# A change to a kernel

A Trainium2 kernel in Tile. Each change is traced through the code before it is run; then its result is given, and at the end why.

## The inputs

From the reference program:

~~~python
D_MODEL = 1024
BATCH = 1
SEQ = 2048
DEPTH = 1
DEC_BATCH = 8
DEC_SEQ = 8
PAST_LEN = 4096
PAGE_SIZE = 128
HEAD_DIM = 64
ATT_HEADS = (D_MODEL // 2) // HEAD_DIM
ATT_KV_HEADS = ATT_HEADS // 4
ATT_GROUP = ATT_HEADS // ATT_KV_HEADS
WINDOW = 128
ATT_BLOCK = WINDOW
ROPE_THETA = 10000.0
GLA_HEADS = 4
GLA_DK = (D_MODEL // 4) // GLA_HEADS
GLA_DV = (D_MODEL // 2) // GLA_HEADS
GLA_RANK = 16
GLA_GATE_TEMP = 16.0
GLA_CHUNK = 16
D_FF = 4 * D_MODEL
ATT_WIDTH = ATT_HEADS * HEAD_DIM
KV_WIDTH = ATT_KV_HEADS * HEAD_DIM
GLA_KW = GLA_HEADS * GLA_DK
GLA_VW = GLA_HEADS * GLA_DV
MIX_WIDTH = ATT_WIDTH + GLA_VW
IN_WIDTH = ATT_WIDTH + 2 * KV_WIDTH + 2 * GLA_KW + 2 * GLA_VW + GLA_RANK
EPS = 1e-6
kernel_name = "hymba_swa_sink_gla_sandwich_step"
_drawn_inputs = setup_inputs
def setup_inputs(seed: int = 0) -> dict:
    key = jax.random.key(seed)
    ks = jax.random.split(key, 20)
    nrm = jax.random.normal
    f32 = jnp.float32
    return {
        "x_prompt": nrm(ks[0], (BATCH, SEQ, D_MODEL), f32),
        "x_sample": nrm(ks[1], (DEC_BATCH, DEC_SEQ, D_MODEL), f32),
        "cache_k": nrm(ks[2], (DEPTH, DEC_BATCH, WINDOW, ATT_KV_HEADS, HEAD_DIM), f32),
        "cache_v": nrm(ks[3], (DEPTH, DEC_BATCH, WINDOW, ATT_KV_HEADS, HEAD_DIM), f32),
        "state_gla": nrm(ks[4], (DEPTH, DEC_BATCH, GLA_HEADS, GLA_DK, GLA_DV), f32),
        "w_in": nrm(ks[5], (DEPTH, D_MODEL, IN_WIDTH), f32) * D_MODEL ** -0.5,
        "w_gk2": nrm(ks[6], (DEPTH, GLA_RANK, GLA_KW), f32) * GLA_RANK ** -0.5,
        "b_gk": 0.02 * nrm(ks[7], (DEPTH, GLA_KW), f32),
        "g_gla": 1.0 + 0.05 * nrm(ks[8], (DEPTH, GLA_DV), f32),
        "sinks": 0.5 * nrm(ks[9], (DEPTH, ATT_HEADS), f32),
        "w_out": nrm(ks[10], (DEPTH, MIX_WIDTH, D_MODEL), f32) * MIX_WIDTH ** -0.5,
        "g_mix_pre": 1.0 + 0.05 * nrm(ks[11], (DEPTH, D_MODEL), f32),
        "g_mix_post": 1.0 + 0.05 * nrm(ks[12], (DEPTH, D_MODEL), f32),
        "g_ffn_pre": 1.0 + 0.05 * nrm(ks[13], (DEPTH, D_MODEL), f32),
        "g_ffn_post": 1.0 + 0.05 * nrm(ks[14], (DEPTH, D_MODEL), f32),
        "w_up": nrm(ks[15], (DEPTH, D_MODEL, D_FF), f32) * D_MODEL ** -0.5,
        "w_down": nrm(ks[16], (DEPTH, D_FF, D_MODEL), f32) * D_FF ** -0.5,
    }
def setup_inputs(seed=0):
    import zlib
    import numpy as np
    out = dict(_drawn_inputs(seed))
    spreads = {}
    factors = {'b_gk': 6.329, 'sinks': 8.0}
    for name, (base, spread) in spreads.items():
        noise = np.random.default_rng([zlib.crc32(name.encode()), seed]).standard_normal(out[name].shape)
        drawn = base * np.exp(spread * noise) if base else spread * noise
        out[name] = jnp.asarray(drawn.astype(out[name].dtype))
    for name, factor in factors.items():
        out[name] = (out[name] * factor).astype(out[name].dtype)
    return out
~~~

## The kernel

This version passes the check below. Parts that the changes do not touch are left out, as marked.

~~~python
from collections import deque
from contextlib import ExitStack
from itertools import chain, cycle, islice
import numpy as np
import concourse.bass as bass
import concourse.tile as tile
from concourse import mybir
from concourse.masks import make_identity
from concourse._compat import with_exitstack
F32 = mybir.dt.float32
F32R = mybir.dt.float32r
U8 = mybir.dt.uint8
AF = mybir.ActivationFunctionType
ALU = mybir.AluOpType
AX = mybir.AxisListType
PSUM = bass.MemoryType.PSUM
DRAM = bass.MemoryType.DRAM
P = 128
D = 1024
KT = D // P
T = 2048
NB = T // P
DB, DT = 8, 8
NS = DB * DT
W = 128
HD = 64
PAST = 4096
DFF = 4096
EPS = 1e-6
NTOK = T + NS
NTILE = NB + 1
A_W = 768
A_N = 384
G_W = 1552
G_N = 388
LEVELS = (64, 32, 16, 8, 4, 2, 1)
NL = len(LEVELS)
S_LEVELS = (4, 2, 1)
SL = len(S_LEVELS)
FC = 256
NFC = DFF // FC
HALVES = (((0, 512), (512, 512)), ((1024, 384), (1408, 384), (1792, 320)))
HALF0 = 8
G_EARLY, G_LATE = (3, 0), (1, 2)
A_FILL, A_LEAD, A_SPLIT = (10, 2), 12, (0, 2, 3)
G_FIRST = (0, 1)
G_NEXT = (NB, *range(2, NB))
G_ORDER = (0, 1, 3, 2)
G_FILL = (10, 6, 19, 16, 9, 4, 9, 8, 2)
WO_PARTS = ((), (0, 1, 2), (3, 4, 5), (6, 7))
B_ORDER = tuple(range(HALF0, NTILE)) + tuple(range(HALF0))
# ... lines 52 to 54 left out
    same = (k // seg) == (t // seg)
# ... lines 56 to 69 left out
def _constants():
    f32 = np.float32
    inv = (10000.0 ** (-np.arange(HD // 2) / (HD // 2))).astype(f32)
    pos = np.concatenate([np.arange(T), PAST + np.tile(np.arange(DT), DB), np.zeros(NTILE * P - NTOK)])
# ... lines 74 to 76 left out
    rope = np.ascontiguousarray(tab.reshape(NTILE, P, 2, HD))
# ... lines 78 to 88 left out
    onehot = (np.arange(NS)[:, None] // DT == np.arange(DB)[None, :]).astype(f32)
    rest = [msk.reshape(P, -1), slev, ssuf, smsk.reshape(NS, -1), onehot]
    rest = np.concatenate([np.pad(a, ((0, P - len(a)), (0, 0))) for a in rest], 1)
    sel = (np.arange(4)[:, None] == j[None, :]).astype(f32)
    return {
# ... lines 94 to 96 left out
        "c_dec": np.concatenate([lev, suf], 1),
        "c_rest": rest,
        "c_smask": smask,
    }
def f32(ap):
    return ap.bitcast(F32)
class InOrder:
    def __init__(self, tc, engine):
        self.tc, self.engine, self.last = tc, engine, None
    def __getattr__(self, name):
        call = getattr(self.engine, name)
        def queued(*a, **k):
            ins = call(*a, **k)
            if self.last is not None:
                how = mybir.DependencyInfo(mybir.DependencyClass.NoSync, mybir.DependencyReason.DATA)
                self.tc.add_manual_dep(ins.ins, self.last, how, reason="in order")
            self.last = ins.ins.name
            return ins
        return queued
@with_exitstack
def hybrid_step_kernel(ctx: ExitStack, tc: tile.TileContext, I, O):
# ... lines 118 to 127 left out
    def rows(i):
        return min(P, NTOK - i * P)
    def x_rows(i):
        return xp[i * P : (i + 1) * P, :] if i < NB else xs
    def y_rows(i):
        return yp[i * P : (i + 1) * P, :] if i < NB else ys
    te, ac, dv = (InOrder(tc, engine) for engine in (nc.tensor, nc.scalar, nc.vector))
    def open_pool(name, side="left"):
        return tc.alloc_tile_pool(name=name, bufs=1, side=side, reuse_waits="tile")
    def bank(shape, kind, name):
        return ps.tile(shape, F32, tag=kind, name=name, bufs=1 if kind in "de" else 2)
    turns = {"aabb": 0, "cdce": 0}
    def next_bank(kinds, name):
        turns[kinds] += 1
        return bank([P, 512], kinds[(turns[kinds] - 1) % len(kinds)], name)
    ps = ctx.enter_context(tc.tile_pool(name="ps", bufs=1, space=PSUM))
    cpool = ctx.enter_context(tc.tile_pool(name="cpool", bufs=1))
    dpool = ctx.enter_context(tc.tile_pool(name="dpool", bufs=1, space=DRAM))
    mix_d = [dpool.tile([P, KT, rows(i)], F32, name=f"mix_d{i}") for i in range(NTILE)]
    xt_d = [dpool.tile([P, 2, KT, rows(i)], F32, name=f"xt_d{i}") for i in range(NTILE)]
    xn_d = [dpool.tile([P, 2, KT, rows(i)], F32, name=f"xn_d{i}") if i >= HALF0 else None for i in range(NTILE)]
    new_d = {name: dpool.tile([NS, P], F32, name=f"new_{name}") for name in "kv"}
    x1_d = [dpool.tile([rows(i), D], F32, name=f"x1_d{i}") for i in range(NTILE)]
    ident = cpool.tile([P, P], F32, name="ident")
    make_identity(nc, ident)
    half = cpool.tile([P, 1], F32, name="half")
    nc.vector.memset(half, -0.5)
    rstd_all = cpool.tile([P, NTILE], F32, name="rstd_all")
    def bcast(pool, src, n, name):
        t = pool.tile([P, n], F32, name=name)
        nc.sync.dma_start(t, src.partition_broadcast(P))
        return t
    def rsqrt_mean(pool, out, ssq, n, m, c=1, vector=nc.vector):
        v = pool.tile([P, c], F32, tag="rs_v", name="rs_v", bufs=4)
        vector.tensor_scalar(v[:n], ssq, 1.0 / m, EPS, op0=ALU.mult, op1=ALU.add)
        e = half[:n] if c == 1 else half[:n].to_broadcast([n, c])
        nc.gpsimd.tensor_tensor(out, v[:n], e, op=ALU.pow)
    def split_copy(hi, lo, src):
        nc.scalar.activation(hi, src, AF.Copy)
        nc.vector.tensor_tensor(lo, src, f32(hi), op=ALU.subtract)
    def split_gained(wh, wl, raw, k):
        g = gcol[:, k : k + 1]
        ac.activation(wh, raw, AF.Copy, scale=g)
        dv.scalar_tensor_tensor(wl, raw, g, f32(wh), op0=ALU.mult, op1=ALU.subtract)
    def load_raw(stg, k, c0, n, name, tag="w_raw", bufs=2):
        raw = stg.tile([P, n], F32, tag=tag, name=f"{name}_raw{k}", bufs=bufs)
        nc.sync.dma_start(raw, w_in[k * P : (k + 1) * P, c0 : c0 + n])
        return raw
    def three(ps, lh, ll, rh, rl, first, last, engine=nc.tensor):
        engine.matmul(ps, lh, rh, start=first, stop=False)
        engine.matmul(ps, lh, rl, start=False, stop=False)
        engine.matmul(ps, ll, rh, start=False, stop=last)
    gcol = cpool.tile([P, KT], F32, name="gcol")
    with nc.allow_non_contiguous_dma(reason="a column of gains"):
        nc.sync.dma_start(gcol, I["g_mix_pre"][0].rearrange("(k p) -> p k", p=P))
    gw = {}
    def open_gw(chunks):
        p_ = open_pool(f"g_w{chunks[0]}", "right")
        for c in chunks:
            gw[c] = (p_, *(p_.tile([P, KT, G_N], F32R, tag=f"w{c}{u}", name=f"wg{c}_{u}") for u in range(2)))
        return p_
    def load_gw(c, k, *stage):
        return c, k, load_raw(sp, k, A_W + c * G_N, G_N, f"wg{c}", *stage)
    def split_gw(c, k, raw):
        nc.gpsimd.tensor_tensor(raw, raw, gcol[:, k : k + 1].to_broadcast([P, G_N]), op=ALU.mult)
        ac.activation(gw[c][1][:, k, :], raw, AF.Copy)
        nc.gpsimd.tensor_tensor(gw[c][2][:, k, :], raw, f32(gw[c][1][:, k, :]), op=ALU.subtract)
    w_pools = [open_gw(G_EARLY)]
    wa_pool = open_pool("wa", "right")
    wh = wa_pool.tile([P, KT, A_W], F32R, name="wa_hi")
    wl = wa_pool.tile([P, KT, A_W], F32R, name="wa_lo")
    gp_pool = open_pool("gp")
    kp = open_pool("consts")
    sp = open_pool("a_s")
    gxTs, ropes, xs_in, xTs, proj, qks, rots, heads, vals = {}, {}, {}, {}, {}, {}, {}, {}, {}
    stores = []
    stages = [("s", 3), ("ph", 2), ("pl", 2), ("qh", 2), ("ql", 2), ("mo", 2), ("qk", 2), ("tb", 1)]
    stages = [t for t in stages for _ in range(t[1])]
    def load_x(i):
        xs_in[i] = x = sp.tile([P, D], F32, tag="x", name=f"x_{i}", bufs=2)
        nc.sync.dma_start(x[: rows(i)], x_rows(i))
        ropes[i] = sp.tile([P, 2, HD], F32, tag="rope", name=f"rope_{i}", bufs=4)
        nc.sync.dma_start(ropes[i], I["c_rope"][i])
    def x_half(i, h, kind="d"):
        n = rows(i)
        if h == 0:
            xTs[i] = [sp.tile([P, KT, P], F32R, tag=t, name=f"{t}_{i}", bufs=2) for t in ("xh", "xl")]
        kk = slice(h * 4, h * 4 + 4)
        pt = bank([P, 4, P], kind, f"xT_{i}_{h}")
        for k in range(4):
            te.transpose(pt[:, k, :n], xs_in[i][:n, (h * 4 + k) * P : (h * 4 + k + 1) * P], ident[:n, :n])
        hi, lo = (t[:, kk, :n] for t in xTs[i])
        return (
            lambda: ac.activation(hi, pt[:, :, :n], AF.Copy),
            lambda: dv.tensor_tensor(lo, pt[:, :, :n], f32(hi), op=ALU.subtract),
        )
    def x_norm(i):
        n = rows(i)
        for u in range(2):
            stores.append((xt_d[i][:, u], f32(xTs[i][u][:, :, :n])))
        junk = sp.tile([P, D], mybir.dt.bfloat16, tag="s", name=f"junk_{i}", bufs=3)
        ssq = sp.tile([P, 1], F32, tag="ssq", name=f"ssq_{i}", bufs=2)
        ac.activation(junk[:n], xs_in[i][:n], AF.Square, accum_out=ssq[:n])
        return lambda: rsqrt_mean(sp, rstd_all[:n, i : i + 1], ssq[:n], n, D, vector=dv)
    def store():
        for dst, src in stores:
            nc.sync.dma_start(dst, src)
        stores.clear()
    def project(i, c, kind="a"):
        n = rows(i)
        xh, xl = xTs[i]
        p_ = bank([P, 512], kind, f"proj_{i}_{c}")
        proj[i, c] = p_
        cc = slice(c * A_N, (c + 1) * A_N)
        for k in range(KT):
            for u, (x, w) in enumerate(((xh, wh), (xh, wl), (xl, wh))):
                te.matmul(
                    p_[:n, :A_N], x[:, k, :n], w[:, k, cc], start=k + u == 0, stop=k == KT - 1 and u == 2
                )
                yield
    def scaled(out, i, src):
        ac.activation(out, src, AF.Copy, scale=rstd_all[: rows(i), i : i + 1])
    def take_first(i):
        n = rows(i)
        qks[i] = sp.tile([P, 10, HD], F32, tag="qk", name=f"qk_{i}", bufs=2)
        scaled(qks[i].rearrange("p h d -> p (h d)")[:n, :A_N], i, proj.pop((i, 0))[:n, :A_N])
    def take_rest(i):
        n = rows(i)
        p_ = proj.pop((i, 1))
        w = 640 - A_N
        scaled(qks[i].rearrange("p h d -> p (h d)")[:n, A_N:640], i, p_[:n, :w])
        vps = p_[:n, w:A_N]
        if i == NB:
            vals[i] = vn = sp.tile([NS, P], F32, name="vn")
            scaled(vn, i, vps)
            return lambda: None
        vh = sp.tile([P, P], F32R, tag="vh", name=f"vh_{i}", bufs=4)
        vl = sp.tile([P, P], F32R, tag="vl", name=f"vl_{i}", bufs=4)
        scaled(vh, i, vps)
        if i == NB - 1:
            vo = sp.tile([P, P], F32, tag="kc", name="vo", bufs=1)
            scaled(vo, i, vps)
            stores.append((O["v_win_prompt"][0, 0].rearrange("w h d -> w (h d)"), vo))
        vals[i] = vh, vl
        rs = rstd_all[:n, i : i + 1]
        return lambda: dv.scalar_tensor_tensor(vl, vps, rs, f32(vh), op0=ALU.mult, op1=ALU.subtract)
    def rotate(i):
        n = rows(i)
        qk, rope = qks.pop(i), ropes.pop(i)
        tb = sp.tile([P, 10, HD], F32, tag="tb", name=f"tb_{i}", bufs=1)
        for hf in range(2):
            sin = rope[:n, 1, hf * 32 : hf * 32 + 32].unsqueeze(1).to_broadcast([n, 10, 32])
            nc.gpsimd.tensor_tensor(
                tb[:n, :, hf * 32 : hf * 32 + 32], qk[:n, :, 32 - hf * 32 : 64 - hf * 32], sin, op=ALU.mult
            )
            if hf == 0:
                yield
        cos = rope[:n, 0, :].unsqueeze(1).to_broadcast([n, 10, HD])
        dv.tensor_tensor(qk[:n], qk[:n], cos, op=ALU.mult)
        yield
        rots[i] = rot = sp.tile([P, 5, 2, HD], F32, tag="rot", name=f"rot_{i}", bufs=1)
        dv.tensor_tensor(
            rot[:n, 0:4].rearrange("p j r d -> p r j d"),
            qk[:n, 0:8].rearrange("p (r j) d -> p r j d", r=2),
            tb[:n, 0:8].rearrange("p (r j) d -> p r j d", r=2),
            op=ALU.add,
        )
        nc.gpsimd.tensor_tensor(rot[:n, 4], qk[:n, 8:10], tb[:n, 8:10], op=ALU.add)
        yield
    def heads_T(i):
        n, rot = rows(i), rots.pop(i)
        if i == NB - 1:
            stores.append((O["k_win_prompt"][0, 0].rearrange("w h d -> w (h d)"), rot[:, 4].rearrange("p r d -> p (r d)")))
        if i == NB:
            for name, new in (("k", rot[:, 4].rearrange("p r d -> p (r d)")), ("v", vals[i])):
                stores.append((new_d[name], new[:NS]))
        pq = bank([P, 4, P], "d", f"pq_{i}")
        for j in range(4):
            te.transpose(pq[:, j, :n], rot[:n, j].rearrange("p r d -> p (r d)"), ident[:n, :n])
        pk = bank([P, P], "b", f"pk_{i}")
        te.transpose(pk[:, :n], rot[:n, 4].rearrange("p r d -> p (r d)"), ident[:n, :n])
        yield
        if i == NB:
            qs = sp.tile([P, DB, 4, DT], F32, name="qs")
            ac.activation(qs, pq[:, :, :NS].rearrange("p j (b t) -> p b j t", b=DB), AF.Copy, scale=0.125)
            kns = sp.tile([P, NS], F32, name="kns")
            ac.activation(kns, pk[:, :NS], AF.Copy)
            heads[i] = qs, kns
            yield
            yield
            return
        qh = sp.tile([P, 4, P], F32R, tag="qh", name=f"qh_{i}", bufs=2)
        ql = sp.tile([P, 4, P], F32R, tag="ql", name=f"ql_{i}", bufs=2)
        ac.activation(qh, pq, AF.Copy, scale=-0.125)
        kh = sp.tile([P, 2, P], F32R, tag="kh", name=f"kh_{i}", bufs=2)
        kl = sp.tile([P, 2, P], F32R, tag="kl", name=f"kl_{i}", bufs=2)
        ac.activation(kh[:, 1, :], pk, AF.Copy)
        if i > 0:
            kh0, kl0 = heads[i - 1][2:]
            ac.activation(kh[:, 0, :], f32(kh0[:, 1, :]), AF.Copy)
        yield
        dv.scalar_tensor_tensor(ql, pq, -0.125, f32(qh), op0=ALU.mult, op1=ALU.subtract)
        dv.tensor_tensor(kl[:, 1, :], pk, f32(kh[:, 1, :]), op=ALU.subtract)
        if i > 0:
            dv.tensor_copy(kl[:, 0, :], f32(kl0[:, 1, :]))
        heads[i] = qh, ql, kh, kl
        yield
    def unit(i, r, jj, mo):
        qh, ql, kh, kl = heads[i]
        vs = [vals[i - 1], vals[i]] if i > 0 else [vals[i]]
        nkt = len(vs)
# ... lines 339 to 343 left out
        s = sp.tile([P, 2, nk + 1], F32, tag="s", name=f"s_{u_}", bufs=3)
        nc.gpsimd.tensor_copy(s[:, :, nk : nk + 1], sink[:, h0 : h0 + 2].unsqueeze(2))
        sc = bank([P, 2, nk], "b", f"sc_{u_}")
        for u in range(2):
            j = jj * 2 + u
            te.matmul(sc[:, u, :], qh[rr, j, :], khf[rr], start=True, stop=False)
            te.matmul(sc[:, u, :], qh[rr, j, :], klf[rr], start=False, stop=False)
            te.matmul(sc[:, u, :], ql[rr, j, :], khf[rr], start=False, stop=True)
        yield
        m = sp.tile([P, 2], F32, tag="m", name=f"m_{u_}", bufs=3)
        for u in range(2):
            dv.tensor_tensor_reduce(
                s[:, u, :nk], sc[:, u, :], amask[:, 2 * P - nk :], scale=1.0,
                scalar=sink[:, h0 + u : h0 + u + 1], op0=ALU.add, op1=ALU.min, accum_out=m[:, u : u + 1],
            )
        yield
        den = sp.tile([P, 2], F32, tag="den", name=f"den_{u_}", bufs=3)
        for u in range(2):
            ac.activation(
                s[:, u, :], s[:, u, :], AF.Exp, scale=-1.0, bias=m[:, u : u + 1], accum_out=den[:, u : u + 1]
            )
        yield
        dv.reciprocal(den, den)
        for u in range(2):
            dv.tensor_scalar(s[:, u, :nk], s[:, u, :nk], den[:, u : u + 1], None, op0=ALU.mult)
        yield
        pT = bank([P, nkt, 2, P], "c", f"pT_{u_}")
# ... lines 371 to 374 left out
        ph = sp.tile([P, nkt, 2 * P], F32R, tag="ph", name=f"ph_{u_}", bufs=2)
        pl = sp.tile([P, nkt, 2 * P], F32R, tag="pl", name=f"pl_{u_}", bufs=2)
        pf = pT.rearrange("p k u q -> p k (u q)")
        ac.activation(ph, pf, AF.Copy)
        yield
        dv.tensor_tensor(pl, pf, f32(ph), op=ALU.subtract)
        yield
        av = bank([P, 2 * P], "e", f"av_{u_}")
        for kt, (vh, vl) in enumerate(vs):
            te.matmul(av, vh, ph[:, kt], start=kt == 0, stop=False)
            te.matmul(av, vh, pl[:, kt], start=False, stop=False)
            te.matmul(av, vl, ph[:, kt], start=False, stop=kt == nkt - 1)
        yield
        ac.activation(mo[rr, jj * 2 : jj * 2 + 2].rearrange("p j q -> p (j q)"), av[rr], AF.Copy)
        if (r, jj) == (1, 1):
            stores.append((mix_d[i][:, 0:4, :], mo))
        yield
    def sample_unit(c, r, cached, kcs, mo):
        qs, kns = heads[NB]
        rr = slice(r * HD, (r + 1) * HD)
        if r == 0:
            pc = bank([P, 4, P], "d", f"pc_{c}")
            for b in range(4):
                te.transpose(pc[:, b, :], cached["k", c][:, b, :], ident)
            kcs[c] = sp.tile([P, 4, P], F32, tag="kc", name=f"kc_{c}", bufs=1)
            dv.tensor_copy(kcs[c], pc)
        kc = kcs[c]
        yield
        sc = bank([P, W + NS], "b", f"ssc_{r}_{c}")
        for b4 in range(4):
            b = c * 4 + b4
            lq = qs[rr, b].rearrange("p j t -> p (j t)")
            o_ = slice(b4 * 32, b4 * 32 + 32)
            te.matmul(sc[o_, :W], lq, kc[rr, b4, :], start=True, stop=True)
            te.matmul(sc[o_, W:], lq, kns[rr, :], start=True, stop=True)
        s = sp.tile([P, W + NS], F32, tag="ss", name=f"ss_{r}_{c}", bufs=2)
        m = sp.tile([P, 1], F32, tag="sm", name=f"sm_{r}_{c}", bufs=2)
        yield
        dv.tensor_tensor_reduce(
            s, sc, smask[:, c, :], scale=1.0, scalar=sinkp[:, r : r + 1], op0=ALU.add, op1=ALU.max, accum_out=m
        )
        neg = sp.tile([P, 1], F32, tag="sneg", name=f"sneg_{r}_{c}", bufs=2)
        dv.tensor_scalar(neg, m, -1.0, None, op0=ALU.mult)
        es = sp.tile([P, 1], F32, tag="ses", name=f"ses_{r}_{c}", bufs=2)
        den = sp.tile([P, 1], F32, tag="sden", name=f"sden_{r}_{c}", bufs=2)
        ac.activation(es, sinkp[:, r : r + 1], AF.Exp, bias=neg)
        ac.activation(s, s, AF.Exp, bias=neg, accum_out=den)
        yield
        dv.tensor_tensor(den, den, es, op=ALU.add)
        dv.reciprocal(den, den)
        dv.tensor_scalar(s, s, den, None, op0=ALU.mult)
        yield
        pt = bank([P, 2, P], "c", f"spt_{r}_{c}")
# ... lines 428 to 430 left out
        pc = sp.tile([P, 2, P], F32, tag="spc", name=f"spc_{r}_{c}", bufs=2)
        dv.tensor_copy(pc[:, 0, :], pt[:, 0, :])
        dv.tensor_copy(pc[:NS, 1, :], pt[:NS, 1, :])
        yield
        av = bank([P, P], "e", f"sav_{r}_{c}")
        te.matmul(av, vals[NB], pc[:NS, 1, :], start=True, stop=False)
        for b4 in range(4):
            o_ = slice(b4 * 32, b4 * 32 + 32)
            te.matmul(av[:, o_], cached["v", c][:, b4, :], pc[:, 0, o_], start=False, stop=b4 == 3)
        yield
        dv.tensor_copy(
            mo[rr, :, c * 32 : c * 32 + 32].rearrange("p j (b t) -> p b j t", b=4),
            av[rr].rearrange("p (b j t) -> p b j t", b=4, j=4),
        )
        if (c, r) == (1, 1):
            stores.append((mix_d[NB][:, 0:4, :], mo))
        yield
    def load_T(i, xT):
        for u in range(2):
            nc.sync.dma_start(f32(xT[u][:, :, : rows(i)]), xt_d[i][:, u])
        return xT
    gps, projected = {}, set()
    def projecting(i, xT, chunks, act=nc.scalar):
        n = rows(i)
        for c in chunks:
            p_ = bank([P, 512], "a", f"gproj_{i}_{c}")
            _, wh, wl = gw[c]
            for k in range(KT):
                for u, (x, w) in enumerate(((xT[0], wh), (xT[0], wl), (xT[1], wh))):
# ... lines 460 to 463 left out
            if i not in gps:
                gps[i] = gp_pool.tile([P, G_W], F32, tag="gp", name=f"gp_{i}", bufs=2)
            act.activation(
                gps[i][:n, c * G_N : (c + 1) * G_N], p_[:n, :G_N], AF.Copy, scale=rstd_all[:n, i : i + 1]
            )
            projected.add((i, c))
    def load_cache(name, c):
        t = sp.tile([P, 4, P], F32, tag=f"cache_{name}", name=f"c{name}_{c}", bufs=1)
        nc.sync.dma_start(t, I[f"cache_{name}"][0, c * 4 : c * 4 + 4].rearrange("b w h d -> w b (h d)"))
        return t
    def load_consts():
        raw = [gp_pool.tile([P, G_W], F32, tag="gp", name=f"c_raw{u}", bufs=2) for u in range(2)]
        nc.sync.dma_start(raw[0][:, : (NL + 2) * P], I["c_dec"])
        nc.sync.dma_start(raw[1][:, : I["c_rest"].shape[1]], I["c_rest"])
        dec = kp.tile([P, (NL + 2) * P], F32R, name="c_dec")
        nc.vector.tensor_copy(dec, raw[0][:, : (NL + 2) * P])
        at = [0]
        def part(n, shape, dtype):
            t = kp.tile([n, *shape], dtype, name=f"c_{at[0]}")
            w = int(np.prod(shape))
            src = raw[1][:n, at[0] : at[0] + w]
            nc.vector.tensor_copy(t.rearrange("p a b -> p (a b)") if len(shape) > 1 else t, src)
            at[0] += w
            return t
# ... lines 488 to 492 left out
        dmsk = kp.tile([P, P], U8, name="dmsk")
        nc.vector.tensor_copy(dmsk, ident)
        wgk = kp.tile([17, 256], F32, name="wgk")
# ... lines 496 to 499 left out
    amask = sp.tile([P, 2 * P], F32, name="amask")
    smask = sp.tile([P, 2, W + NS], F32, name="smask")
    sinkp = sp.tile([P, 2], F32, name="sinkp")
    def run(products, n=None):
        deque(products if n is None else islice(products, n), 0)
    def start():
        nonlocal sink
        raws = {}
        def raw(c, k):
            tag, bufs = stages[(c * KT + k) % len(stages)]
            raws[c, k] = load_raw(sp, k, c * A_N, A_N, f"wa{c}", tag, bufs)
        def split(c, k):
            cc = slice(c * A_N, (c + 1) * A_N)
            split_gained(wh[:, k, cc], wl[:, k, cc], raws[c, k], k)
        def split_x(i, h, kind="d"):
            for part in x_half(i, h, kind):
                part()
        load_x(0)
        for k in range(4):
            raw(0, k)
        load_x(1)
        for k in range(4, KT):
            raw(0, k)
        first = [project(i, 0) for i in range(2)]
        split_x(0, 0, "c")
        for k in range(2):
            split(0, k)
        split_x(0, 1, "c")
        for k in range(2, 4):
            split(0, k)
        run(first[0], 6)
        split_x(1, 0)
        for k in range(4, 6):
            split(0, k)
        run(first[0], 6)
        split_x(1, 1, "e")
        for k in range(6, KT):
            split(0, k)
        norms = [x_norm(i) for i in range(2)]
        run(first[0])
        run(first[1], 12)
        for k in range(KT):
            raw(1, k)
            split(1, k)
            if k == 3:
                for norm in norms:
                    norm()
                take_first(0)
        run(first[1])
        nc.sync.dma_start(amask, I["c_amask"])
        sink = bcast(sp, I["sinks"][0], 8, "sink")
        dv.tensor_scalar(sink, sink, -1.0, None, op0=ALU.mult)
        sel = sp.tile([4, P], F32, tag="kc", name="sel", bufs=1)
        nc.sync.dma_start(sel, I["c_sel"])
        sinkj = sp.tile([4, 2], F32, name="sinkj")
        with nc.allow_non_contiguous_dma(reason="a few sinks"):
            nc.sync.dma_start(sinkj, I["sinks"][0].rearrange("(r j) -> j r", r=2))
        load_x(2)
        run(project(0, 1, "b"))
        second = project(1, 1, "b")
        take_first(1)
        rest = take_rest(0)
        run(second, 4)
        x2 = x_half(2, 0)
        x2[0]()
        turn = rotate(0)
        next(turn)
        next(turn)
        x2[1]()
        rest()
        run(second, 8)
        x2 = x_half(2, 1)
        x2[0]()
        run(turn)
        x2[1]()
        norm = x_norm(2)
        load_x(3)
        store()
        run(second)
        run(heads_T(0))
        norm()
        take_rest(1)()
        pj = bank([P, 2], "e", "pj")
        te.matmul(pj, sel, sinkj, start=True, stop=True)
        ac.activation(sinkp, pj, AF.Copy)
        run(fill, A_LEAD)
    def split_some(n):
        for _ in range(min(n, len(weights))):
            c, k, raw, stage = weights.popleft()
            split_gw(c, k, raw)
            if stage and late:
                weights.append((*load_gw(*late.popleft(), *stage), stage))
    early, late = (deque((c, k) for c in cs for k in range(KT)) for cs in (G_EARLY, G_LATE))
    weights = deque()
    fill = chain.from_iterable(project(i, c) for i in range(2, NTILE) for c in range(2))
    sink = None
    start()
    behind = iter(())
    kcs, cached = {}, {}
    def units():
        for i in range(NB):
            mo = sp.tile([P, 4, P], F32, tag="mo", name=f"mo_{i}", bufs=2)
            for u in range(4):
                yield unit(i, u // 2, u % 2, mo)
        mo = sp.tile([P, 4, NS], F32, name="mo_s")
        for c in range(2):
            for r in range(2):
                yield sample_unit(c, r, cached, kcs, mo)
    queue = units()
    now = next(queue)
    next(now)
    for i in range(NB):
        if i + 4 < NTILE:
            load_x(i + 4)
        if i == NB - 1:
            wa_pool.release()
            w_pools.append(open_gw(G_LATE))
            for n in range(4):
                stage = ("w_raw", 2) if n % 2 else ("x", 2)
# ... lines 619 to 628 left out
        if i >= NB - 2:
            t = i - NB + 2
            gxTs[t] = load_T(t, [sp.tile([P, KT, P], F32R, tag=x, name=f"g{x}_{t}", bufs=2) for x in ("xh", "xl")])
            fill = chain(fill, projecting(t, gxTs[t], G_EARLY, ac))
        new = i + 3 < NTILE
        turn = rotate(i + 1)
        for u in range(4):
            ahead = next(queue)
            next(now)
            next(behind, None)
            next(now)
            if u == 1 and i + 2 < NTILE:
                take_first(i + 2)
            elif u == 3 and i + 2 < NTILE:
                rest = take_rest(i + 2)
            if u == 2 and new:
                norm = x_norm(i + 3)
            run(fill, A_FILL[0])
            next(behind, None)
            next(behind, None)
            if u < 2 and new:
                hi, lo = x_half(i + 3, u)
                hi()
            elif u == 2:
                steps = heads_T(i + 1)
                next(steps)
                next(steps)
            run(fill, A_FILL[1])
            if u < 2:
                next(turn)
            elif u == 3:
                next(steps)
# ... lines 661 to 665 left out
            if u == 1:
                next(turn)
            elif u == 3:
                if new:
                    norm()
                if i + 2 < NTILE:
                    rest()
            if u in A_SPLIT or i == NB - 1:
                split_some(1)
            next(now)
            behind, now = now, ahead
    store()
    fill = chain(fill, *(projecting(t, gxTs[t], G_LATE, ac) for t in G_FIRST))
    for n in range(4):
        ahead = next(queue, None)
        next(now)
        next(behind)
        if n == 0:
            cached["k", 1] = load_cache("k", 1)
        run(fill, 10)
        next(now)
        next(behind)
        next(behind)
        if n == 2:
            cached["v", 1] = load_cache("v", 1)
        split_some(4)
        run(fill, 14)
        next(now)
        if ahead:
            next(ahead)
        next(now)
        behind, now = now, ahead
    split_some(16)
    run(behind)
    store()
    run(fill)
    for name in "kv":
        win = O[f"{name}_win_sample"][0].rearrange("b w h d -> b w (h d)")
        nc.sync.dma_start(win[:, : W - DT], I[f"cache_{name}"][0][:, DT:].rearrange("b w h d -> b w (h d)"))
        nc.sync.dma_start(win[:, W - DT :], new_d[name].rearrange("(b t) d -> b t d", b=DB))
    sp.release()
    sp = open_pool("g_s")
    def places(name, shape, n=1, kind=F32):
        return cycle([sp.tile(shape, kind, name=f"{name}{u}") for u in range(n)])
    S = [sp.tile([P, 2, 2 * P], F32, name=f"S{u}") for u in range(2)]
    glrT = [sp.tile([32, P], F32, name=f"glrT{u}") for u in range(2)]
    AT = sp.tile([P, 4, P], F32, name="AT")
    kds = places("kd", [P, 256], 2)
    ogs, mos = places("og", [P, 4, P]), places("mo", [P, 4, P])
    XK = sp.tile([P, 2, NL, P], F32, name="XK")
    XQ = sp.tile([P, 2, NL, 2, P // 2], F32, name="XQ")
    sgs, prs = places("sg", [P, 512]), places("pr", [P, 256])
    qds = places("qd", [P, 2, P], 2)
    decs = places("dec", [P, 2, NL + 1, P])
    qks = places("qk", [P, 2, 2, P], 2)
    zts, lhs, lls = places("zt", [P, 256], 2), places("lh", [P, 256], 2, F32R), places("ll", [P, 256], 2, F32R)
    def x_place(name, shape=(P, KT, P), kind=F32R):
        return [sp.tile(list(shape), kind, tag=f"gx{u}", name=f"gx{u}_{name}", bufs=2) for u in range(2)]
    x_first = x_place(G_NEXT[0])
    gp_s = sp.tile([P, G_W], F32, name="gp_s")
    s0_place = sp.tile([P, DB, P], F32, name="s0")
    s_dec = sp.tile([P, 2, SL + 1, NS], F32, name="s_dec")
    s_kd = sp.tile([NS, 256], F32, name="s_kd")
    s_xk = sp.tile([P, 2, SL, NS], F32, name="s_xk")
    s_xq = sp.tile([P, 2, SL, 2, NS // 2], F32, name="s_xq")
    s_qd = sp.tile([P, 2, 2, NS], F32, name="s_qd")
    s_at = sp.tile([NS, 4, NS], F32, name="s_at")
    s_oT = sp.tile([P, 4, NS], F32, name="s_oT")
    s_qk = sp.tile([P, 2, 2, NS], F32, name="s_qk")
    s_sg = sp.tile([NS, 512], F32, name="s_sg")
    s_kx = sp.tile([NS, 2, P], F32, name="s_kx")
    for u in range(2):
        nc.vector.memset(glrT[u], 1.0)
        nc.vector.memset(S[u], 0.0)
    nc.gpsimd.memset(XQ, 0.0)
    nc.gpsimd.memset(XK, 0.0)
    nc.gpsimd.memset(AT, 0.0)
    for t in (s_xk, s_xq, s_qd, s_at):
        nc.gpsimd.memset(t, 0.0)
    def decays(i, gp, n, kind="d"):
        assert {(i, c) for c in range(4)} <= projected or i < NB
        gt = glrT[i % 2]
        pg = bank([P, P], kind, f"pg_{i}")
        te.transpose(pg[:16, :n], gp[:n, 1536:1552], ident[:n, :n])
        nc.scalar.activation(gt[:16, :n], pg[:16, :n], AF.Copy)
        yield G_FILL[1], True
        z = bank([P, 256], kind, f"z_{i}")
        te.matmul(z[:n], gt[:17, :n], wgk, start=True, stop=True)
        t = next(zts)
# ... lines 755 to 762 left out
    def gate(i, gp, n):
        gr = gp[:n, 1024:1536]
        t = next(sgs) if n == P else s_sg
        nc.scalar.activation(t[:n], gr, AF.Abs)
        nc.scalar.activation(t[:n], t[:n], AF.Exp, scale=-1.0)
        nc.scalar.activation(t[:n], t[:n], AF.Ln, bias=1.0)
        nc.vector.scalar_tensor_tensor(t[:n], gr, 0.0, t[:n], op0=ALU.min, op1=ALU.subtract)
        nc.scalar.activation(t[:n], t[:n], AF.Exp)
        nc.gpsimd.tensor_tensor(t[:n], t[:n], gr, op=ALU.mult)
        t4 = t[:n].rearrange("p (h d) -> p h d", h=4)
        nc.gpsimd.tensor_tensor(t4, t4, ggla[:n].unsqueeze(1).to_broadcast([n, 4, P]), op=ALU.mult)
        return t
    def qk_T(i, gp, n, kind="d"):
        pt = bank([P, 2, 2, n], kind, f"gqk_{i}")
        for g in range(2):
            for a in range(2):
                src = gp[:n, (1 - a) * 256 + g * P : (1 - a) * 256 + (g + 1) * P]
                te.transpose(pt[:, g, a, :], src, ident[:n, :n])
        qk = next(qks) if n == P else s_qk
        nc.vector.tensor_copy(qk[:, :, 0, :], pt[:, :, 0, :])
        nc.scalar.activation(qk[:, :, 1, :], pt[:, :, 1, :], AF.Copy, scale=0.125)
        return qk
    def halves(t, b):
        v = t.rearrange("p g (m s b) -> p s g m b", s=2, b=b)
        return v[:, 0], v[:, 1]
    def leveled(xk, xq, dec, qk, l, b, n):
        dl, dr = halves(dec[:, :, l, :], b)
        nc.vector.tensor_tensor(halves(xk[:, :, l, :n], b)[0], dl, halves(qk[:, :, 0, :], b)[0], op=ALU.mult)
        qr = halves(qk[:, :, 1, :], b)[1]
        for r in range(2):
            rr = slice(r * HD, (r + 1) * HD)
            nc.vector.tensor_tensor(
                xq[rr, :, l, r, : n // 2].rearrange("p g (m b) -> p g m b", b=b), dr[rr], qr[rr], op=ALU.mult
            )
    def put_level(at, gm, mk, b, n):
        dst = halves(at, b)[1]
        m = mk.rearrange("p (m b) -> p m b", b=b).unsqueeze(1).to_broadcast([n, 4, n // (2 * b), b])
        nc.vector.copy_predicated(dst, m, gm.rearrange("p h (m b) -> p h m b", b=b))
    def put_diagonal(i, at, gp, n):
        pr = next(prs)
        nc.vector.scalar_tensor_tensor(pr[:n], gp[:n, 0:256], 0.125, gp[:n, 256:512], op0=ALU.mult, op1=ALU.mult)
        dg = sp.tile([P, 4], F32, tag="dg", name=f"dg_{i}", bufs=2)
        nc.vector.tensor_reduce(dg[:n], pr[:n].rearrange("p (h d) -> p h d", h=4), op=ALU.add, axis=AX.X)
        nc.vector.copy_predicated(
            at, dmsk[:n, :n].unsqueeze(1).to_broadcast([n, 4, n]), dg[:n].unsqueeze(2).to_broadcast([n, 4, n])
        )
    def finish_out(i, og_src, sg, n, kind):
        ssq = sp.tile([P, 4], F32, tag="ossq", name=f"ossq_{i}", bufs=2)
        junk = sp.tile([P, P], mybir.dt.bfloat16, tag="ojunk", name=f"ojunk_{i}", bufs=1)
        for h in range(4):
            nc.scalar.activation(junk[:n], og_src(h), AF.Square, accum_out=ssq[:n, h : h + 1])
        rs = sp.tile([P, 4], F32, tag="ors", name=f"ors_{i}", bufs=2)
# ... lines 815 to 821 left out
        yield G_FILL[3], True
        pt = bank([P, 4, P], kind, f"ogT_{i}")
        for h in range(4):
            te.transpose(pt[:, h, :n], og[:n, h, :], ident[:n, :n])
# ... lines 826 to 829 left out
        else:
            mo = next(mos)
            nc.scalar.activation(mo[:, :, :n], pt[:, :, :n], AF.Copy)
            nc.sync.dma_start(mix_d[i][:, 4:8, :], mo[:, :, :n])
    def prelude(i, gp, og=iter(())):
        assert {(i, 0), (i, 1)} <= projected
        next(og, None)
        qk = qk_T(i, gp, P)
        yield G_FILL[0], True
        assert (i, 3) in projected
        lh, ll = yield from decays(i, gp, P)
        deque(og, 0)
        pre[i] = lh, ll, qk
        yield G_FILL[2], True
    def gla(i, gp):
        lh, ll, qk = pre.pop(i)
        dec = next(decs)
        decf = dec.rearrange("p g l t -> p g (l t)")
# ... lines 848 to 861 left out
        ex = nc.scalar.activation(kd, e_, AF.Exp, scale=1.0 / 16)
        nc.gpsimd.tensor_tensor(kd, kd, gp[:, 256:512], op=ALU.mult)
        with tc.issue_after(ex.ins):
            sg = gate(i, gp, P)
        at = AT
        put_diagonal(i, at, gp, P)
        for l, b in enumerate(LEVELS):
            leveled(XK, XQ, dec, qk, l, b, P)
        qd = next(qds)
        nc.vector.tensor_tensor(qd, qk[:, :, 1, :], dec[:, :, NL, :], op=ALU.mult)
        for l0 in range(0, NL, 2):
            yield G_FILL[6], True
# ... lines 874 to 914 left out
    def gla_sample(gp):
# ... lines 916 to 922 left out
        yield
        qk = qk_T(i, gp, NS, "b")
        yield
        for g in range(2):
# ... lines 927 to 985 left out
    def load_mix(i):
        n = rows(i)
        p_, c = gw[G_ORDER[0]][0], G_ORDER[0]
        m = p_.tile([P, 3, KT, P], F32R, tag=f"w{c}{i % 2}", name=f"mt_{i}")
        ks = KT // 2 if i == NB - 1 else KT
        nc.sync.dma_start(f32(m[:, 0, :ks, :n]), mix_d[i][:, :ks])
        split_copy(m[:, 1, :ks, :n], m[:, 2, :ks, :n], f32(m[:, 0, :ks, :n]))
        parts = [[m[:, u, k, :n] for k in range(ks)] for u in (1, 2)]
        if i == NB - 1:
            for t, late in zip(parts, late_mix):
                t.extend(late[:, h, :] for h in range(4))
        return parts
    def out_projecting(te, i, banks):
        n = rows(i)
        mh, ml = mixes.pop(i, None) or load_mix(i)
        for c in range(2):
            p_ = next_bank("aabb", f"out_{i}_{c}")
            cc = slice(c * 512, (c + 1) * 512)
            for k in range(KT):
                for u, (x, w) in enumerate(((mh, wo[k][0]), (mh, wo[k][1]), (ml, wo[k][0]))):
                    te.matmul(p_[:n], x[k], w[:, cc], start=k + u == 0, stop=k == KT - 1 and u == 2)
                    yield
            banks.append(p_)
    def out_proj(i):
        banks = []
        for _ in out_projecting(nc.tensor, i, banks):
            pass
        return banks
    def load_wo(ks, c):
        parts = [gw[c][0].tile([P, 3, D], F32R, tag=f"w{c}{u}", name=f"wo{u}_{c}") for u in range(2)]
# ... lines 1016 to 1030 left out
        for i, after in zip(G_NEXT, (*G_NEXT[1:], None)):
# ... lines 1032 to 1048 left out
        for i, after in zip(B_ORDER, B_ORDER[2:4]):
# ... lines 1050 to 1056 left out
    fill = products()
# ... lines 1058 to 1075 left out
    hT = [hp.tile([P, KT * (NTOK - HALF0 * P)], F32R, name=f"hT{u}") for u in range(2)]
    f_pre = open_pool("f_pre")
    sp = open_pool("o_s")
    gpost = bcast(sp, I["g_mix_post"][0], D, "gpost")
    gpre = bcast(sp, I["g_ffn_pre"][0], D, "gpre")
    def block_T(u, b0, bn, t0):
        return hT[u][:, (b0 - t0) * KT : (b0 - t0 + bn) * KT].rearrange("p (k t) -> p k t", k=KT)
    def load_x(i):
        x = sp.tile([P, D], F32, tag="x", name=f"bx_{i}", bufs=2)
        return x, nc.sync.dma_start(x[: rows(i)], x_rows(i))
# ... lines 1086 to 1090 left out
    def residual(i, banks):
        n = rows(i)
        x = res_x.pop(i, None) or load_x(i)[0]
        ssq = sp.tile([P, 5], F32, tag="ssq", name=f"bssq_{i}", bufs=2)
        junk = sp.tile([P, D], mybir.dt.bfloat16, tag="junk", name=f"bjunk_{i}", bufs=1)
# ... lines 1096 to 1101 left out
        x1 = sp.tile([P, D], F32, tag="x1", name=f"x1_{i}", bufs=2)
# ... lines 1103 to 1116 left out
        else:
            dst = [
                sp.tile([P, KT, P], F32R, tag=f"xo{u}", name=f"xo{u}_{i}", bufs=1)[:, :, :n] for u in range(2)
# ... lines 1120 to 1130 left out
    def load_ffn(stg, hf, fc):
        parts = ring.setdefault((hf, fc), [])
        for which in range(2):
            for m in range(2):
                if len(parts) <= 2 * which + m:
                    load_part(stg, hf, fc, which, m)
        return parts
    def load_part(stg, hf, fc, which, m, tag="wraw"):
        c0 = fc * FC + m * P
        raw = stg.tile([P, D], F32, tag=tag, name=f"wr{which}_{hf}_{fc}_{m}", bufs=2)
# ... lines 1141 to 1147 left out
        pair = [
            home.tile([P, D], F32R, tag=f"w{which}{m}{fc % 2}{u}", name=f"w{which}{u}_{hf}_{fc}_{m}", bufs=1)
# ... lines 1150 to 1165 left out
    sp = open_pool("f_s")
    gpost = bcast(sp, I["g_ffn_post"][0], D, "gfpost")
    def finish(i, fi):
        n = rows(i)
        x1 = sp.tile([P, D], F32, tag="x1", name=f"fx1_{i}", bufs=1)
        nc.sync.dma_start(x1[:n], x1_d[i])
        junk = sp.tile([P, D], mybir.dt.bfloat16, tag="junk", name=f"fjunk_{i}", bufs=1)
        ssq = sp.tile([P, 1], F32, tag="fssq", name=f"fssq_{i}", bufs=2)
        nc.scalar.activation(junk[:n], fi[:n], AF.Square, accum_out=ssq[:n])
        rs = sp.tile([P, 1], F32, tag="frs", name=f"frs_{i}", bufs=2)
        rsqrt_mean(sp, rs[:n], ssq[:n], n, D)
        nc.vector.scalar_tensor_tensor(fi[:n], fi[:n], rs[:n], gpost[:n], op0=ALU.mult, op1=ALU.mult)
        nc.gpsimd.tensor_tensor(fi[:n], fi[:n], x1[:n], op=ALU.add)
        nc.sync.dma_start(y_rows(i), fi[:n])
    def freed(slot, name):
        which, m, u = slot // 4, slot // 2 % 2, slot % 2
        home = f_pre if slot < 2 else wp
        return f32(home.tile([P, D], F32R, tag=f"w{which}{m}0{u}", name=name, bufs=1))
    def finish_half(i, fi, c):
        n, dd = rows(i), slice(c * 512, (c + 1) * 512)
        if c == 0:
            ssq = sp.tile([P, 4], F32, tag="lssq", name=f"lssq_{i}", bufs=2)
            ending[i] += (freed(4 + i % 3, f"fg_{i}"), ssq)
        _, fg, ssq = ending[i]
        junk = sp.tile([P, D], mybir.dt.bfloat16, tag="junk", name=f"ljunk_{i}_{c}", bufs=1)
# ... lines 1191 to 1197 left out
    def finish_rest(i):
        n = rows(i)
        x1, fg, ssq = ending.pop(i)
        nc.vector.scalar_tensor_tensor(fg[:n], fg[:n], ssq[:n, 3:4], x1[:n], op0=ALU.mult, op1=ALU.add)
        nc.sync.dma_start(y_rows(i), fg[:n])
    ending = {}
    def load_half(hf):
        blocks = HALVES[hf]
        for b0, bn in blocks:
            for i in range(b0 // P, (b0 + bn + P - 1) // P):
                for u in range(2):
                    q = slice(i * P - b0, i * P - b0 + rows(i))
                    nc.sync.dma_start(f32(block_T(u, b0, bn, blocks[0][0])[:, :, q]), xn_d[i][:, u])
    def up(hf, fc, b0, bn):
# ... lines 1212 to 1214 left out
        for m in range(2):
# ... lines 1216 to 1221 left out
            s2 = sp.tile([P, 512], F32, tag="s2", name=f"s2_{fc}_{b0}_{m}", bufs=2)
            nc.scalar.activation(s2[:, :bn], p_[:, :bn], AF.Relu)
            nc.scalar.activation(s2[:, :bn], s2[:, :bn], AF.Square)
            sh = sp.tile([P, 512], F32R, tag="sh", name=f"sh_{fc}_{b0}_{m}", bufs=4)
            sl = sp.tile([P, 512], F32R, tag="sl", name=f"sl_{fc}_{b0}_{m}", bufs=4)
# ... lines 1227 to 1231 left out
    def down(hf, fc, b0, bn, sq, parts):
        tiles = range(b0 // P, (b0 + bn + P - 1) // P)
# ... lines 1234 to 1237 left out
        for i in tiles:
            n = rows(i)
            q = slice(i * P - b0, i * P - b0 + n)
            if fc == 0:
                f[i] = sp.tile([P, D], F32, tag="f", name=f"f_{i}", bufs=9)
# ... lines 1243 to 1257 left out
    behind = None
# ... lines 1259 to 1274 left out
_INS = ["x_prompt", "x_sample", "cache_k", "cache_v", "state_gla", "w_in", "w_gk2", "b_gk", "g_gla", "sinks",
        "w_out", "g_mix_pre", "g_mix_post", "g_ffn_pre", "g_ffn_post", "w_up", "w_down"]
_OUTS = [
# ... lines 1278 to 1286 left out
def kernel(**inputs):
# ... lines 1288 to 1292 left out
    for name, a in {**given, **_constants()}.items():
        arrays[f"in_{name}"] = a
        ins[name] = nc.dram_tensor(f"in_{name}", a.shape, mybir.dt.from_np(a.dtype), kind="ExternalInput").ap()
    for name, shape in _OUTS:
        outs[name] = nc.dram_tensor(f"out_{name}", shape, F32, kind="ExternalOutput").ap()
# ... lines 1298 to 1302 left out
~~~

## The check

Each version is built for the chip and then run in the instruction-level simulator with its race detector on. The run must end, and the outputs must be finite and agree with the reference within bounds. A version can fail by a data race, a semaphore race, a deadlock, NaN or inf, wrong values, a read of memory that it has not written, or a refusal by the build. The simulator fills memory that was never written with NaN and refuses most reads of bytes that still belong to an earlier tile. Tile gives a tile its slot at its first write; tiles of one tag take their slots in the order in which the code first writes them, while other ready work may be reordered; a deadlock over slots is found when the kernel is built.

## Change 1, to the kernel above

~~~diff
--- before.py
+++ after.py
@@ -189,6 +189,9 @@
     def load_gw(c, k, *stage):
         return c, k, load_raw(sp, k, A_W + c * G_N, G_N, f"wg{c}", *stage)
     def split_gw(c, k, raw):
+        if c in G_LATE:
+            split_gained(gw[c][1][:, k, :], gw[c][2][:, k, :], raw, k)
+            return
         nc.gpsimd.tensor_tensor(raw, raw, gcol[:, k : k + 1].to_broadcast([P, G_N]), op=ALU.mult)
         ac.activation(gw[c][1][:, k, :], raw, AF.Copy)
         nc.gpsimd.tensor_tensor(gw[c][2][:, k, :], raw, f32(gw[c][1][:, k, :]), op=ALU.subtract)
@@ -201,17 +204,19 @@
     sp = open_pool("a_s")
     gxTs, ropes, xs_in, xTs, proj, qks, rots, heads, vals = {}, {}, {}, {}, {}, {}, {}, {}, {}
     stores = []
-    stages = [("s", 3), ("ph", 2), ("pl", 2), ("qh", 2), ("ql", 2), ("mo", 2), ("qk", 2), ("tb", 1)]
+    stages = [("cache_k", 1), ("cache_v", 1), ("s", 3), ("ph", 2), ("pl", 2), ("qh", 2), ("ql", 2), ("mo", 2), ("tb", 1)]
     stages = [t for t in stages for _ in range(t[1])]
     def load_x(i):
         xs_in[i] = x = sp.tile([P, D], F32, tag="x", name=f"x_{i}", bufs=2)
         nc.sync.dma_start(x[: rows(i)], x_rows(i))
         ropes[i] = sp.tile([P, 2, HD], F32, tag="rope", name=f"rope_{i}", bufs=4)
         nc.sync.dma_start(ropes[i], I["c_rope"][i])
+    def x_parts(i):
+        return [sp.tile([P, KT, P], F32R, tag=t, name=f"{t}_{i}", bufs=2) for t in ("xh", "xl")]
     def x_half(i, h, kind="d"):
         n = rows(i)
-        if h == 0:
-            xTs[i] = [sp.tile([P, KT, P], F32R, tag=t, name=f"{t}_{i}", bufs=2) for t in ("xh", "xl")]
+        if i not in xTs:
+            xTs[i] = x_parts(i)
         kk = slice(h * 4, h * 4 + 4)
         pt = bank([P, 4, P], kind, f"xT_{i}_{h}")
         for k in range(4):
@@ -286,7 +291,7 @@
         dv.tensor_tensor(qk[:n], qk[:n], cos, op=ALU.mult)
         yield
         rots[i] = rot = sp.tile([P, 5, 2, HD], F32, tag="rot", name=f"rot_{i}", bufs=1)
-        dv.tensor_tensor(
+        nc.gpsimd.tensor_tensor(
             rot[:n, 0:4].rearrange("p j r d -> p r j d"),
             qk[:n, 0:8].rearrange("p (r j) d -> p r j d", r=2),
             tb[:n, 0:8].rearrange("p (r j) d -> p r j d", r=2),
@@ -397,7 +402,7 @@
             for b in range(4):
                 te.transpose(pc[:, b, :], cached["k", c][:, b, :], ident)
             kcs[c] = sp.tile([P, 4, P], F32, tag="kc", name=f"kc_{c}", bufs=1)
-            dv.tensor_copy(kcs[c], pc)
+            ac.activation(kcs[c], pc, AF.Copy)
         kc = kcs[c]
         yield
         sc = bank([P, W + NS], "b", f"ssc_{r}_{c}")
@@ -511,41 +516,40 @@
         def split(c, k):
             cc = slice(c * A_N, (c + 1) * A_N)
             split_gained(wh[:, k, cc], wl[:, k, cc], raws[c, k], k)
-        def split_x(i, h, kind="d"):
+        def split_x(i, h, kind):
             for part in x_half(i, h, kind):
                 part()
         load_x(0)
+        xTs[0] = x_parts(0)
         for k in range(4):
             raw(0, k)
         load_x(1)
         for k in range(4, KT):
             raw(0, k)
+        for k in range(KT):
+            raw(1, k)
         first = [project(i, 0) for i in range(2)]
+        second = [project(i, 1, "b") for i in range(2)]
         split_x(0, 0, "c")
-        for k in range(2):
-            split(0, k)
+        split(0, 0)
+        split(0, 1)
         split_x(0, 1, "c")
         for k in range(2, 4):
             split(0, k)
-        run(first[0], 6)
-        split_x(1, 0)
-        for k in range(4, 6):
+        run(first[0], 12)
+        split_x(1, 0, "d")
+        split_x(1, 1, "e")
+        run(first[1], 12)
+        for k in range(4, KT):
             split(0, k)
-        run(first[0], 6)
-        split_x(1, 1, "e")
-        for k in range(6, KT):
-            split(0, k)
+            for f in first:
+                run(f, 3)
+        for k in range(KT):
+            split(1, k)
+            run(second[0], 3)
         norms = [x_norm(i) for i in range(2)]
-        run(first[0])
-        run(first[1], 12)
-        for k in range(KT):
-            raw(1, k)
-            split(1, k)
-            if k == 3:
-                for norm in norms:
-                    norm()
-                take_first(0)
-        run(first[1])
+        for norm in norms:
+            norm()
         nc.sync.dma_start(amask, I["c_amask"])
         sink = bcast(sp, I["sinks"][0], 8, "sink")
         dv.tensor_scalar(sink, sink, -1.0, None, op0=ALU.mult)
@@ -555,34 +559,32 @@
         with nc.allow_non_contiguous_dma(reason="a few sinks"):
             nc.sync.dma_start(sinkj, I["sinks"][0].rearrange("(r j) -> j r", r=2))
         load_x(2)
-        run(project(0, 1, "b"))
-        second = project(1, 1, "b")
-        take_first(1)
+        x2 = [*x_half(2, 0), *x_half(2, 1, "e")]
+        take_first(0)
         rest = take_rest(0)
-        run(second, 4)
-        x2 = x_half(2, 0)
         x2[0]()
         turn = rotate(0)
         next(turn)
         next(turn)
+        rest()
+        run(second[1])
+        x2[2]()
         x2[1]()
+        run(turn)
+        x2[3]()
+        take_first(1)
+        rest = take_rest(1)
         rest()
-        run(second, 8)
-        x2 = x_half(2, 1)
-        x2[0]()
-        run(turn)
-        x2[1]()
         norm = x_norm(2)
         load_x(3)
         store()
-        run(second)
+        run(fill, A_LEAD // 2)
         run(heads_T(0))
         norm()
-        take_rest(1)()
         pj = bank([P, 2], "e", "pj")
         te.matmul(pj, sel, sinkj, start=True, stop=True)
         ac.activation(sinkp, pj, AF.Copy)
-        run(fill, A_LEAD)
+        run(fill, A_LEAD - A_LEAD // 2)
     def split_some(n):
         for _ in range(min(n, len(weights))):
             c, k, raw, stage = weights.popleft()
@@ -688,14 +690,15 @@
         next(behind)
         if n == 2:
             cached["v", 1] = load_cache("v", 1)
-        split_some(4)
         run(fill, 14)
         next(now)
+        split_some(4)
         if ahead:
             next(ahead)
         next(now)
         behind, now = now, ahead
-    split_some(16)
+    next(behind)
+    run(fill, 8)
     run(behind)
     store()
     run(fill)
~~~

### Trace

1. Hunks in order.
 - `split_gw`: chunks in `G_LATE` = (1, 2) go through `split_gained` (`ac`, `dv`) instead of gpsimd, `ac`, gpsimd.
 - `stages`: tags `cache_k`, `cache_v` come in at the front and `qk` (2) goes.
 - `x_parts`: tiles `xh_i`, `xl_i` made by a helper, early for i = 0.
 - `rotate`: the add into `rot[:n, 0:4]` moves from `dv` to gpsimd.
 - `sample_unit`: the copy of `pc` (bank d) to `kc` moves from `dv` to `ac`.
 - `start`: new order of raws, splits, products, banks a to e.
 - Tail: `split_some(4)` now follows `run(fill, 14)`; `split_some(16)` goes; `next(behind)` and `run(fill, 8)` come in.

2. `stages`. Counts are 1+1+3+2+2+2+2+2+1 = 16, so index `(c * KT + k) % 16` gives each raw its own slot: (0,0) cache_k, (0,1) cache_v, (0,2..4) s, (0,5..6) ph, (0,7),(1,0) pl, (1,1..2) qh, (1,3..4) ql, (1,5..6) mo, (1,7) tb. Does any `bufs` disagree with another user? `load_cache` has `bufs=1`, `s` 3, `tb` 1: they agree. A raw has 384*4 = 1536 bytes against 2048 for a cache tile, so no tag grows. Since all 16 are first uses, issuing `raw(1, k)` before any split meets no occupied slot.

3. Later users of those slots. `junk_0`, `junk_1` (tag s) are written after all splits, so raws (0,2), (0,3) have had their readers. `tb_0` follows split(1,7). The slots of `cache_k`/`cache_v` return after splits (0,0), (0,1). All these orders run forward in the code.

4. `x_parts`. `if i not in xTs` replaces `h == 0`: for i = 0 the dict is filled beforehand, for 1 and 2 at h = 0, and h = 1 finds the entry. Nothing printed pops `xTs`, and slots come at first write, so the order stays xh_0, xh_1, xh_2.

5. Product counts in `start`. first[0]: 12 + 4*3 = 24. first[1]: 12 + 12 = 24. second[0]: 8*3 = 24. second[1]: run to the end. Are weights written first? The first 12 of both use k = 0..3, split before. In the loop, `split(0, k)` for k = 4..7 comes before `run(f, 3)` for that k. `split(1, k)` precedes each three of second[0]; second[1] runs after all. x: `split_x(0, 0)`, `(0, 1)` precede first[0]; both halves of x 1 precede first[1]. No product is traced before its operand's write.

6. Banks and possible cycles, with `te`, `ac`, `dv` each held in order.
 - c: xT_0_0, xT_0_1, two slots.
 - d: xT_1_0, xT_2_0, pq_0. xT_2_0 needs the split of xT_1_0, already queued. pq_0 needs `x2[0]`, `x2[1]`, both before `heads_T(0)`.
 - e: xT_1_1, xT_2_1, pj. pj needs `x2[2]`, `x2[3]`, both earlier.
 - a: proj_0_0, proj_1_0, proj_2_0. The last needs `take_first(0)`, queued before the fill.
 - b: proj_0_1, proj_1_1, pk_0. pk_0 needs `take_rest(0)` and the first `rest()`.
 
 Does `ac` wait for a `te` entry that waits for a later `ac` entry? `take_first(1)` and `take_rest(1)` need second[1]; ahead of it on `te` stand xT_2_0 and xT_2_1, whose banks wait only for earlier splits, and whose x_2 needs the Square of x_0, also earlier. No cycle.

7. The slot of xh_2 belongs to xh_0, and the store of xh_0 comes later, in `store()`, than `x2[0]()`. Is that a deadlock? The store needs only xh_0 written and runs on the sync queue, which is not wrapped in `InOrder`; it can be issued while `ac` waits. Other readers are first[0] and second[0], both ahead on `te`, and the subtracts into xl_0, earlier on `dv`. load_x(3) needs x_1, whose transposes and Square are earlier on their queues. Nothing points back to `x2[0]`.

8. `x2` and `rest`. The list is hi0, lo0, hi1, lo1; indices 0, 2, 1, 3 are each called once, each lo after its hi. The first `rest()` is item 0's, called before rebinding to `take_rest(1)`, then called again. The fill of 6 reads k = 0, 1 of xh_2, xl_2, after `x2[1]`; the next 6 read k = 2, 3. `norm` for 0 and 1 precedes `take_first(0)`.

9. `rotate` on gpsimd. Operands `rot`, `qk`, `tb` are SBUF fp32 with three free dims, so the Trainium skill's ban on PSUM for GpSimd is not touched. The skill warns that its cores do not order one another across Pool instructions; here each partition is written and read on the same partition, hence by one core. `qk` times cos on `dv` is a tracked cross-engine dependency.

10. `kc` on `ac`. An fp32 PSUM read to SBUF is legal for ScalarE. kc_1 waits for the score products of s(0,0) and s(0,1); in tail n = 1, `next(now)` issues those of s(0,1) before `next(ahead)` starts s(1,0). pc_0 takes bank d after pq_16, which `heads_T(16)` reads at u = 2. Order runs forward.

11. Late split on `dv`. `wl = raw * g - wh` is the same form as for wa; `raw` is left unmodified, `gcol` is written at the start. The late pool takes over the place of `wa`; are its readers done on `te`? Fill taken before i = 15: 12 + 15*48 = 732, past the 720 project products. They are ahead on the queue.

12. Tail: is each late weight split before a product that reads it is traced? Fill order is 720 project, 48 early t0, 48 early t1, 48 late t0 (chunk 1 then 2), 48 late t1. After the main loop 12 + 16*48 = 780 are taken. n = 0 takes to 804, n = 1 to 828, n = 2 to 852, n = 3 to 876. Late begins at 816.
 Splits: i = 15 calls `split_some(1)` four times, so with no early weight left 4 late are ready (chunk 1, k 0..3). New order: 8 after n = 0, 12 after n = 1, 16 after n = 2.
 n = 1 reads 12 late products: chunk 1, k 0..3, with 8 ready. n = 2 reads up to product 36: chunk 1 to the end and chunk 2, k 0..3, which is 12 weights with exactly 12 ready. n = 3 has all 16. The 8 added products and `run(fill)` follow.

13. The margin in step 12 is zero. The loading of early weights is in left-out lines (619 to 628). In the passing code early product 45 to 47 is reached at i = 15, u = 2, so at most two early splits could fall into i = 15. Three splits per earlier i, with the early pool open from the start, give ample calls to empty 16 beforehand. The printed lines show no leftover. With none, `split_some(16)` was redundant: 4 + 16 calls for 16 late weights.

14. Generator ends. After n = 3, s(1,1) has had five steps: one as `ahead`, four as `now`. s(0,0) stands three plain `next(behind)` in unchanged code, so at least eight yields exist, and the added `next(behind)` is a sixth: no StopIteration. Its mo store is appended by `run(behind)` before `store()`.

15. Weighing: slots, banks and operand orders close. The riskiest new access is the n = 2 read of chunk 2, k = 3; it closes on `split_some(4)` of n = 1, given that early weights are gone by i = 15, which unseen lines settle. The forecast is a pass, with that tight count as the main doubt (an unwritten read otherwise).

Verdict before the run: it passes the check (chance of passing: 77 in 100).

### Result

The version passed the check.

## Why change 1 passed

A near version deadlocked:

~~~text
DeadlockException: Deadlock detected!
Tile qk_0_306 (needed by I-307, InstActivation from kernel.py::109) is waiting for a slot of tag 'qk' of pool 'a_s' (bufs=2); all of that tag's slots are held by wa1_raw5_194, wa1_raw6_196.
Tile x_4_482 (needed by I-483, InstDMACopy from kernel.py::211) is waiting for a slot of tag 'x' of pool 'a_s' (bufs=2); all of that tag's slots are held by x_2_336, x_3_411.
Tile rope_4_484 (needed by I-485, InstDMACopy from kernel.py::213) is waiting for a slot of tag 'rope' of pool 'a_s' (bufs=4); all of that tag's slots are held by rope_0_162, rope_1_174, rope_2_338, rope_3_413.
[cut]
~~~

From that version to this one (the hunks that bear on the fault; 4 others are left out):

~~~diff
--- before.py
+++ after.py
@@ -205,5 +205,5 @@
     gxTs, ropes, xs_in, xTs, proj, qks, rots, heads, vals = {}, {}, {}, {}, {}, {}, {}, {}, {}
     stores = []
-    stages = [("s", 3), ("ph", 2), ("pl", 2), ("qh", 2), ("ql", 2), ("mo", 2), ("qk", 2), ("tb", 1)]
+    stages = [("cache_k", 1), ("cache_v", 1), ("s", 3), ("ph", 2), ("pl", 2), ("qh", 2), ("ql", 2), ("mo", 2), ("tb", 1)]
     stages = [t for t in stages for _ in range(t[1])]
     def load_x(i):
@@ -527,28 +530,25 @@
             raw(1, k)
         first = [project(i, 0) for i in range(2)]
+        second = [project(i, 1, "b") for i in range(2)]
         split_x(0, 0, "c")
-        for k in range(2):
-            split(0, k)
+        split(0, 0)
+        split(0, 1)
         split_x(0, 1, "c")
         for k in range(2, 4):
             split(0, k)
-        run(first[0], 6)
-        split_x(1, 0)
-        for k in range(4, 6):
+        run(first[0], 12)
+        split_x(1, 0, "d")
+        split_x(1, 1, "e")
+        run(first[1], 12)
+        for k in range(4, KT):
             split(0, k)
-        run(first[0], 6)
-        split_x(1, 1, "e")
-        for k in range(6, KT):
-            split(0, k)
-        norms = [x_norm(i) for i in range(2)]
-        run(first[0])
-        run(first[1], 12)
+            for f in first:
+                run(f, 3)
         for k in range(KT):
             split(1, k)
-            if k == 3:
-                for norm in norms:
-                    norm()
-                take_first(0)
-        run(first[1])
+            run(second[0], 3)
+        norms = [x_norm(i) for i in range(2)]
+        for norm in norms:
+            norm()
         nc.sync.dma_start(amask, I["c_amask"])
         sink = bcast(sp, I["sinks"][0], 8, "sink")
@@ -560,32 +560,30 @@
             nc.sync.dma_start(sinkj, I["sinks"][0].rearrange("(r j) -> j r", r=2))
         load_x(2)
-        run(project(0, 1, "b"))
-        second = project(1, 1, "b")
-        take_first(1)
+        x2 = [*x_half(2, 0), *x_half(2, 1, "e")]
+        take_first(0)
         rest = take_rest(0)
-        run(second, 4)
-        x2 = x_half(2, 0)
         x2[0]()
         turn = rotate(0)
         next(turn)
         next(turn)
+        rest()
+        run(second[1])
+        x2[2]()
         x2[1]()
+        run(turn)
+        x2[3]()
+        take_first(1)
+        rest = take_rest(1)
         rest()
-        run(second, 8)
-        x2 = x_half(2, 1)
-        x2[0]()
-        run(turn)
-        x2[1]()
         norm = x_norm(2)
         load_x(3)
         store()
-        run(second)
+        run(fill, A_LEAD // 2)
         run(heads_T(0))
         norm()
-        take_rest(1)()
         pj = bank([P, 2], "e", "pj")
         te.matmul(pj, sel, sinkj, start=True, stop=True)
         ac.activation(sinkp, pj, AF.Copy)
-        run(fill, A_LEAD)
+        run(fill, A_LEAD - A_LEAD // 2)
     def split_some(n):
         for _ in range(min(n, len(weights))):
~~~

The easiest place to break it is the slot order of raw weights staged under tags that compute tiles use later. All `raw(1, k)` loads are issued before any split, so a staged slot stays held until its split has run.

In the near version `("qk", 2)` was in `stages`. Entries 13 and 14 of 16 gave both `qk` slots to `wa1_raw5` and `wa1_raw6`. At `k == 3` of the split loop `take_first(0)` queued the write of `qk_0` on `ac`, ahead of `split(1, 5)` and `split(1, 6)`. `InOrder` keeps `ac` in that order, so `qk_0` waited for slots whose releasing reads stood behind it. The message names this: `qk_0` waits, "held by wa1_raw5_194, wa1_raw6_196". The waits of `x_4` and `rope_4` are likely consequences.

This version drops `qk` from `stages`, puts in `cache_k` and `cache_v`, and calls `take_first(0)` after the whole split loop. Either alone appears enough from the code (not run). The original kernel has the same `stages` and early call, but `raw(1, k)` stood inside the loop, so `qk_0` came first and raw 6 could take the slot that raw 5 gave back.

On a chip. No chip run of this version is shown, and a pass in the simulator leaves that open.

The trace in hindsight. The forecast was right. Steps 2 and 3 decide it: each of the 16 raws has its own slot, and the users traced there come after the splits. The recount of indices agrees, as do 12 + 12 = 24, 780, 816 and the tail totals 804, 828, 852, 876.

Step 6 is false in "`take_first(1)` and `take_rest(1)` need second[1]": `take_first(1)` pops `proj[1, 0]`, which first[1] fills; only `take_rest(1)` needs second[1]. The absence of a cycle is unaffected.

Steps 12 and 13 assume one yield per product in `projecting` and no early weight left over; both rest on left-out lines. The pass settles that no late weight was read before it was written, and that no slot cycle exists at build time.

To carry over. When loads staged under borrowed tags are all moved ahead of the code that frees them, check for each tag whether its next tile is written, on an engine held in order, before the reads that release the staged tiles.
